# A change to a kernel

A Trainium2 kernel in raw Bass. Each change is traced through the code before it is run; then its result is given, and at the end why.

## The inputs

From the reference program:

~~~python
D_MODEL = 1024
BATCH = 1
SEQ = 512
DEPTH = 2
N_A_LAYERS = DEPTH // 2
N_B_LAYERS = DEPTH - N_A_LAYERS
CONV_WIDTH = 3
D_FF = 2816
N_HEADS = 8
QK_NOPE_DIM = 128
QK_ROPE_DIM = 64
V_HEAD_DIM = 128
Q_LORA_RANK = 512
KV_LORA_RANK = 256
ROPE_THETA = 10000.0
RMS_EPS = 1e-6
Q_BLOCK = 128
DEPTH_2 = 1
HEAD_DIM = 64
A_GROUPS = 4
A_WIDTH = A_GROUPS * HEAD_DIM
CHUNK = 128
B_HEADS = 6
B_WIDTH = B_HEADS * HEAD_DIM
DIL_PAIRS = ((128, 1), (512, 4), (2048, 16))
C_HEADS_PER_GROUP = 2
C_GROUPS = len(DIL_PAIRS)
C_HEADS = C_GROUPS * C_HEADS_PER_GROUP
C_WIDTH = C_HEADS * HEAD_DIM
C_DILATIONS = tuple(d for (w, d) in DIL_PAIRS for _ in range(C_HEADS_PER_GROUP))
N_OFFSETS = DIL_PAIRS[0][0] // DIL_PAIRS[0][1] + 1
MIX_WIDTH = A_WIDTH + B_WIDTH + C_WIDTH
IN_WIDTH = 2 * A_WIDTH + 3 * B_WIDTH + 3 * C_WIDTH
EPS = 1e-6
N_MOD = 6
_drawn_inputs = setup_inputs
def setup_inputs(seed=0):
    out = dict(first_inputs(seed))
    for name, value in second_inputs(seed + 1).items():
        if name != "x":
            out[name + "_2"] = value
    return out
def setup_inputs(seed=0):
    import zlib
    import numpy as np
    out = dict(_drawn_inputs(seed))
    spreads = {}
    factors = {'b_mix_norm': 8.0,
     'b_q_norm': 8.0,
     'kv_in_norm': 8.0,
     'kv_norm': 8.0,
     'ffn_norm': 2.939,
     'g_sgu_2': 5.374,
     'conv_b_2': 4.281,
     'b_sp_2': 2.811}
    for name, (base, spread) in spreads.items():
        noise = np.random.default_rng([zlib.crc32(name.encode()), seed]).standard_normal(out[name].shape)
        drawn = base * np.exp(spread * noise) if base else spread * noise
        out[name] = __import__('jax').numpy.asarray(drawn.astype(out[name].dtype))
    for name, factor in factors.items():
        out[name] = (out[name] * factor).astype(out[name].dtype)
    return out
~~~

## The kernel

This version passes the check below. Parts that the changes do not touch are left out, as marked.

~~~python
from contextlib import ExitStack
import numpy as np
import concourse.bass as bass
from concourse import mybir
F32 = mybir.dt.float32
F32R = mybir.dt.float32r
I32 = mybir.dt.int32
BF16 = mybir.dt.bfloat16
ACT = mybir.ActivationFunctionType
ALU = mybir.AluOpType
AX_X = mybir.AxisListType.X
P = 128
D = 1024
KD = D // P
S = 512
D_FF = 2816
FF = D_FF // P
HEADS = 8
# ... lines 19 to 24 left out
HD = 64
A_W, B_W, C_W = 256, 384, 384
GROUPS = A_W // HD
B_HEADS = B_W // HD
QK_SCALE = HD ** -0.5
# ... lines 30 to 75 left out
def build(nc, w_tiles, ada_tiles, c_in, x_in, vec_in, const_in, rope_in, mask1_in, mask2_in, gsgu_in, wsp_in, pos_in, out):
    T0, M0, DONE_T, DONE_M = schedule()
# ... lines 78 to 81 left out
    with ctx:
        def sb(name, shape, dt=F32, stack=ctx):
            return stack.enter_context(nc.sbuf_tensor(name, shape, dt))
# ... lines 85 to 87 left out
        XH = sb("XH", [P, KD, S], F32R)
        XL = sb("XL", [P, KD, S], F32R)
# ... lines 90 to 109 left out
        st = ExitStack()
# ... lines 111 to 116 left out
        st = ExitStack()
        HH = sb("HH", [P, FF, S], F32R, st)
        HL = sb("HL", [P, FF, S], F32R, st)
# ... lines 120 to 124 left out
        st = ExitStack()
# ... lines 126 to 128 left out
        st = ExitStack()
        KN = sb("KN", [P, HEADS, S], F32, st)
        VT = sb("VT", [P, HEADS, S], F32, st)
# ... lines 132 to 135 left out
        st2 = ExitStack()
        CL = sb("CL", [P, KKV, S], F32, st2)
        CLH = sb("CLH", [P, KKV, S], F32R, st2)
        CLL = sb("CLL", [P, KKV, S], F32R, st2)
# ... lines 140 to 142 left out
        OL = sb("OL", [P, HEADS, S], F32R, st)
        st.close()
        st = ExitStack()
        FT = sb("FT", [P, 12, S], F32, st)
        BV = sb("BV", [P, 4, B_W], F32, st)
        CV0 = sb("CV0", [P, 4, P], F32, st)
        CV12 = sb("CV12", [P, 4, 2 * P], F32, st)
        WS = sb("WS", [P, GROUPS, P], F32, st)
        MK1 = sb("MK1", [P, 4, S], F32, st)
# ... lines 152 to 161 stand in the diff
        ZB = [sb(f"ZB{i}", [P, S], F32, st2) for i in range(6)]
        EB = [sb(f"EB{i}", [P, S], F32, st2) for i in range(3)]
        SP = sb("SP", [P, 8, S], F32, st2)
# ... lines 165 to 174 stand in the diff
        SB = (4, 5, 2, 3)
        ps = [ctx.enter_context(nc.psum_tensor(f"ps{i}", [P, S], F32)) for i in range(8)]
        MIXED = (ps[7], ps[4])
        s_in = {n: sem(f"s_in_{n}") for n in ("x0", "x1", "x2", "x3", "c", "vec", "const", "rope", "gsgu", "wsp", "mask", "pos")}
# ... lines 179 to 181 left out
        s_pe = sem("s_pe")
        s_ev = sem("s_ev")
# ... lines 184 to 211 left out
        s_aux = sem("s_aux")
        s_auxev = sem("s_auxev")
        s_lh = sem("s_lh")
        s_ll = sem("s_ll")
        s_qk = sem("s_qk")
# ... lines 217 to 235 left out
        s_ya = sem("s_ya")
        s_y2h = sem("s_y2h")
        s_y2l = sem("s_y2l")
        s_z = sem("s_z")
        s_zb = sem("s_zb")
        s_ln = sem("s_ln")
        s_sp = sem("s_sp")
        s_r = sem("s_r")
        s_wa = sem("s_wa")
        s_w = sem("s_w")
        s_bo = sem("s_bo")
        s_cz = sem("s_cz")
        s_cm = sem("s_cm")
# ... lines 249 to 252 left out
        s_cc = sem("s_cc")
# ... lines 254 to 260 left out
        def cc(name):
            return cst[:, C[name][0]:C[name][0] + C[name][1]]
        def at(t, i):
            return t[:, i, :] if isinstance(i, int) else t[:, bass.ds(i, 1), :].rearrange("p a b -> p (a b)")
        def f32(ap):
            return ap.bitcast(F32)
# ... lines 267 to 272 left out
        AUX_V, AUX_2 = 0, HEADS
        N_TOK = 2 * (A_W // P) + C_W // P + B_W // P
        AUX_YA = AUX_2 + N_TOK
        BLOCKS_A = 4 * HEADS
        STEPS_B = []
        for i in range(2 * B_HEADS + 2):
            if i < 2 * B_HEADS:
                STEPS_B.append((i // 4 * 2, 3 - i % 4))
# ... lines 281 to 287 stand in the diff
        class Chain:
            def __init__(self, eng, s):
                self.eng, self.s, self.n, self.i, self.per = eng, s, 0, None, 0
            def enter(self, i, per):
# ... lines 292 to 295 left out
            def step(self, ins):
                ins.then_inc(self.s, 1)
                self.n += 1
            def wait(self):
                self.eng.wait_ge(self.s, self.n if self.i is None else self.i * self.per + self.n)
            def link(self, ins):
                self.step(ins)
                self.wait()
# ... lines 304 to 318 left out
        def _(sp):
            def load(t, slot, first=False):
                if not first:
                    sp.wait_ge(s_lo, t - (RAW - 1))
                src = w_tiles[t] if isinstance(t, int) else \
                    w_tiles[bass.ds(t, 1), :, :].rearrange("a p n -> p (a n)")
                sp.dma_start(raw[:, slot, :], src).then_inc(s_raw[slot], 16)
            def load_ada(a, slot, first=False):
                if not first:
                    sp.wait_ge(s_ada, a - (ADA - 1))
                src = ada_tiles[a] if isinstance(a, int) else \
                    ada_tiles[bass.ds(a, 1), :, :].rearrange("a p n -> p (a n)")
                sp.dma_start(ada[:, slot, :], src).then_inc(s_ada_in[slot], 16)
# ... lines 332 to 371 left out
        def _(act):
# ... lines 373 to 482 left out
            for k in range(KQ):
                if k > 1:
                    ahead(T0["DQ"] + k)
                act.wait_ge(s_ev, M0["DQ"] + k + 1)
# ... lines 487 to 490 left out
            for m in range(KQ):
                act.wait_ge(s_nb, NB_Q + m + 1)
                nc.scalar.activation(XH[:, m, :], QL[:, m, :], ACT.Copy, scale=vcol("q_norm", m)).then_inc(s_lh, 1)
# ... lines 494 to 497 left out
            def head_hi(h):
                act.wait_ge(s_pv, 4 * h + 4)
                nc.scalar.activation(OH[:, h, :], ps[h % 2][:, :], ACT.Copy).then_inc(s_oh, 1)
            for a in range(BLOCKS_A + 1):
                if a < BLOCKS_A:
                    L = (a % 4 + 1) * P
# ... lines 504 to 506 left out
                    nc.scalar.activation(PB[a % 4][:, 0:L], ps[SB[a % 4]][:, 0:L], ACT.Exp,
                                         bias=stat[:, 1, a:a + 1], scale=MLA_SCALE,
                                         accum_out=stat[:, 2, a:a + 1]).then_inc(s_p, 1)
                b = a - 1
                if b >= 0:
                    L = (b % 4 + 1) * P
                    act.wait_ge(s_rs, b + 1)
                    nc.scalar.activation(PB[b % 4][:, 0:L], PB[b % 4][:, 0:L], ACT.Copy,
                                         scale=stat[:, 3, b:b + 1]).then_inc(s_pn, 1)
# ... lines 516 to 522 left out
            act.dma_start(MK1[:, :, :], mask1_in).then_inc(s_in["mask"], 16)
            act.dma_start(MK2[:, :], mask2_in).then_inc(s_in["mask"], 16)
# ... lines 525 to 527 left out
            nc.scalar.activation(nt[:, 2:4, :], nt[:, 0:2, :], ACT.Sqrt).then_inc(s_root, 1)
            def modulated(nb0, shift):
                for m in range(KD):
                    act.wait_ge(s_nb, nb0 + m + 1)
# ... lines 532 to 537 stand in the diff
                    act.wait_ge(s_arg, 1)
                    nc.scalar.activation(sin_t[:, :], RA[:, :], ACT.Sin, scale=vcol("sin_sign", 0)).then_inc(s_trig, 1)
                    act.wait_ge(s_arg, 2)
                    nc.scalar.activation(cos_t[:, :], RB[:, :], ACT.Sin).then_inc(s_trig, 1)
                if k == 7:
                    act.wait_ge(s_auxev, AUX_2 + 4)
                    nc.scalar.activation(VV[:, :, :], VV[:, :, :], ACT.Gelu_apprx_tanh).then_inc(s_gelu, 1)
                    nc.scalar.activation(U[:, :, :], U[:, :, :], ACT.Gelu_apprx_tanh).then_inc(s_gelu, 1)
                if k == 9:
# ... lines 547 to 585 stand in the diff
                    act.wait_ge(s_cm, u + 1)
                    nc.scalar.activation(PC[u % 3][:, :], ZC[u % 2][:, :], ACT.Exp, bias=cstat[:, 1, u:u + 1],
                                         accum_out=cstat[:, 2, u:u + 1]).then_inc(s_cp, 1)
                b = u - 1
                if b >= 0:
                    act.wait_ge(s_crs, b + 1)
                    nc.scalar.activation(PC[b % 3][:, :], PC[b % 3][:, :], ACT.Copy, scale=cstat[:, 3, b:b + 1])\
# ... lines 593 to 598 stand in the diff
            token_root(N_F2)
            modulated(NB_F2, 3)
            up(2, "UP2", True)
# ... lines 602 to 604 left out
        def _(dve):
# ... lines 606 to 611 left out
            def add_square(n, m, k):
# ... lines 613 to 615 left out
                v.tensor_tensor(acc[:, :], acc[:, :], SQ[:, k % 2, :], ALU.add).then_inc(s_acc, 1)
            def inverse(n, dst):
                dve.wait_ge(s_root, n + 1)
                v.reciprocal(dst[:, :], dst[:, :]).then_inc(s_rb, 1)
                dve.wait_ge(s_rb, n + 1)
                ch.link(v.memset(acc[:, :], 0.0))
            def lo_half(dst_h, dst_l, src, g, done_h, sem_l):
                dve.wait_ge(*done_h)
                v.scalar_tensor_tensor(dst_l, src, g, f32(dst_h), ALU.mult, ALU.subtract).then_inc(sem_l, 1)
            def product(M, i=0, per=0):
                dve.wait_ge(s_pe, i * per + DONE_M[M])
            def residual(phase, tiles_per_m, e, gname, n, gate=None, beside=None, second=False):
                per = 4 * tiles_per_m
                def body(i):
                    for k in range(4):
                        m, M = i * 4 + k, M0[phase] + k
                        product(M, i, per)
                        bank = ps[M % 4][:, :]
                        if gate is None:
                            ins = v.tensor_tensor(at(X, m), bank, at(X, m), ALU.add)
                        else:
                            g = gm[:, gate, m:m + 1] if isinstance(m, int) else \
                                gm[:, gate, :][:, bass.ds(m, 1)]
                            ins = v.scalar_tensor_tensor(at(X, m), bank, g, at(X, m), ALU.mult, ALU.add)
                        ins.then_inc(s_ev, 1)
# ... lines 641 to 643 left out
                        if second:
                            dve.wait_ge(s_sq2, m + 1)
                            dve.wait_ge(s_acc2, m + 2)
                            v.tensor_tensor(rbl[:, :], rbl[:, :], AT[:, k % 2, :], ALU.add).then_inc(s_acc2, 1)
# ... lines 648 to 654 left out
            def up(f, phase, deferred):
                w = f"ffn_conv{f}"
                zero_pads()
                def body(i):
                    for j in range(2):
                        jj = i * 2 + j
                        for half, (pad, dst) in enumerate(((TG, CG), (TU, CU))):
                            M = M0[phase] + 2 * j + half
                            product(M, i, 4)
                            if deferred:
                                ins = v.tensor_tensor(pad[:, 2:S + 2], ps[M % 4][:, :], rb[:, :], ALU.mult)
# ... lines 666 to 744 left out
            def rope(M, dst, scale=1.0, by=None):
                if ropes[0]:
                    dve.wait_ge(s_qk, ropes[0])
                ropes[0] += 1
                product(M)
                x = ps[M % 4]
                if by is not None:
                    v.tensor_tensor(RA[:, :], x[:, :], by[:, :], ALU.mult).then_inc(s_ev, 1)
                    dve.wait_ge(s_ev, M + 1)
                    x = RA
                for row in range(0, P, 32):
                    other = row ^ 32
                    ch.step(v.scalar_tensor_tensor(RB[row:row + 32, :], x[other:other + 32, :], scale,
                                                   sin_t[other:other + 32, :], ALU.mult, ALU.mult))
                if by is not None:
                    ch.wait()
                ins = v.scalar_tensor_tensor(RA[:, :], x[:, :], scale, cos_t[:, :], ALU.mult, ALU.mult)
                if by is None:
                    ins.then_inc(s_ev, 1)
                    dve.wait_ge(s_ev, M + 1)
                    ch.wait()
                else:
                    ch.link(ins)
                v.tensor_tensor(dst, RA[:, :], RB[:, :], ALU.add).then_inc(s_qk, 1)
# ... lines 769 to 813 left out
            v.tensor_copy(mask16[:, 0, :], cc("ident")).then_inc(s_m16, 1)
# ... lines 815 to 818 left out
            for a in range(BLOCKS_A + 3):
# ... lines 820 to 826 left out
                if 0 <= b:
                    L = (b % 4 + 1) * P
# ... lines 829 to 857 left out
            v.tensor_scalar(nt[:, 1, :], nt[:, 1, :], 1.0 / D, EPS, ALU.mult, ALU.add).then_inc(s_ms, 1)
# ... lines 859 to 864 left out
            def modulated(e, nb0, row, shift, r):
                for m in range(KD + 1):
# ... lines 867 to 871 left out
                    if m >= 1:
                        k = m - 1
                        dve.wait_ge(s_xh, KD * e + k + 1)
                        v.scalar_tensor_tensor(XL[:, k, :], AT[:, k % 2, :],
                                               mod[:, shift * KD + k:shift * KD + k + 1], f32(XH[:, k, :]),
                                               ALU.add, ALU.subtract).then_inc(s_xl, 1)
# ... lines 878 to 892 left out
            def angle(dst, quarter):
                ch.link(v.tensor_scalar(acc[:, :], rbl[:, :], 1.0 / two_pi, quarter, ALU.mult, ALU.add))
                ch.link(v.tensor_scalar(acc[:, :], acc[:, :], magic, None, ALU.add))
                ch.link(v.tensor_scalar(acc[:, :], acc[:, :], -magic, None, ALU.add))
                ch.link(v.scalar_tensor_tensor(dst[:, :], acc[:, :], -part1, rbl[:, :], ALU.mult, ALU.add))
                ch.link(v.scalar_tensor_tensor(dst[:, :], acc[:, :], -part2, dst[:, :], ALU.mult, ALU.add))
                ch.link(v.scalar_tensor_tensor(dst[:, :], acc[:, :], -part3, dst[:, :], ALU.mult, ALU.add))
                ch.link(v.tensor_scalar(dst[:, :], dst[:, :], quarter * two_pi, limit, ALU.add, ALU.min))
                v.tensor_scalar(dst[:, :], dst[:, :], -limit, None, ALU.max).then_inc(s_arg, 1)
            def in_tile(k):
# ... lines 903 to 916 stand in the diff
                aux = AUX_2 + k
                if k < 2:
                    take(aux, VV[:, :, k * P:(k + 1) * P], blocks)
                elif k < 4:
                    take(aux, U[:, :, (k - 2) * P:(k - 1) * P], blocks)
                elif k == 4:
                    take(aux, CV0[:, :, :], blocks)
                elif k < 7:
                    take(aux, CV12[:, :, (k - 5) * P:(k - 4) * P], blocks)
# ... lines 926 to 933 left out
            def v_norm():
# ... lines 935 to 939 left out
                v.tensor_tensor(VN[:, :, :], VN[:, :, :], gsgu[:, :].unsqueeze(1).to_broadcast([P, 4, A_W]),
                                ALU.mult).then_inc(s_vn, 1)
            def gating():
                dve.wait_ge(s_mixed, 1)
                dve.wait_ge(s_gelu, 2)
                for g in range(GROUPS):
                    last = v.scalar_tensor_tensor(
                        YA[:, :, g * HD:(g + 1) * HD],
# ... lines 948 to 953 stand in the diff
                    in_take(k - 1)
                if k < KD:
                    first_result(k)
# ... lines 957 to 959 left out
                if k == 5:
                    angle(RB, 0.25)
                    ch.link(v.memset(acc[:, :], 0.0))
                if k == 8:
                    v_squares()
                if k == 10:
# ... lines 966 to 1026 stand in the diff
                b = u - 1
                if 0 <= b < 8:
                    dve.wait_ge(s_cp, b + 1)
                    v.reciprocal(cstat[:, 3, b:b + 1], cstat[:, 2, b:b + 1]).then_inc(s_crs, 1)
                b = u - 2
                if 0 <= b:
# ... lines 1033 to 1042 stand in the diff
            token_inverse(N_F2)
            ch.link(v.memset(acc[:, :], 0.0))
            dve.wait_ge(s_bc, 3)
            modulated(E_F2, NB_F2, 1, 3, ps[4])
# ... lines 1047 to 1054 left out
        def _(pe):
            mm = nc.tensor.matmul
            def tile_ready(t, i=0, per=0):
                pe.wait_ge(s_lo, i * per + (t + 1))
            def bank_free(M, i=0, per=0):
                if M >= 4:
                    pe.wait_ge(s_ev, i * per + (M - 3))
                elif not isinstance(i, int) or i > 0:
                    pe.wait_ge(s_ev, i * per + (M - 3))
# ... lines 1064 to 1069 left out
            def wide(t, M, i=0, per=0, before=None, src=(XH, XL)):
                tile_ready(t, i, per)
                bank_free(M, i, per)
                for k in range(KD):
                    if before:
                        before(k)
                    last = dot(ps[M % 4][:, :], t, k, src[0][:, k, :], src[1][:, k, :], k == 0, k == KD - 1)
                last.then_inc(s_pe, 1)
            def inputs(e):
                return lambda k: pe.wait_ge(s_xl, KD * e + k + 1)
            def sum_squares(n):
                pe.wait_ge(s_acc, SQ0[n + 1])
                mm(ps[4][:, :], cc("ones"), acc[:, :], start=True, stop=True).then_inc(s_ssum, 1)
            def token_squares(src, col):
                for n in range(4):
                    last = mm(ps[4][:, col + n:col + n + 1], src[:, n * P:(n + 1) * P], cc("ones")[:, 0:1],
                              start=True, stop=True)
                last.then_inc(s_ssum, 1)
            def spread(count, bank, src):
                pe.wait_ge(s_dg, count)
                mm(bank[:, :], cc("ones"), src[:, :], start=True, stop=True).then_inc(s_bc, 1)
# ... lines 1091 to 1116 left out
            def down(f, phase):
                def body(i):
                    for k in range(4):
                        M = M0[phase] + k
                        bank_free(M, i, 4)
                        for j in range(3):
# ... lines 1123 to 1126 left out
                            for b in range(n):
                                c = BLK * j + b
                                last = dot(ps[M % 4][:, :], t, b, HH[:, c, :], HL[:, c, :], c == 0, c == FF - 1)
# ... lines 1130 to 1133 left out
            def turn(aux, M, strided=False):
# ... lines 1135 to 1137 left out
                for n in range(4):
                    src = AT[:, aux % 2, n::4] if strided else AT[:, aux % 2, n * P:(n + 1) * P]
                    last = nc.tensor.transpose(ps[5 + aux % 2][:, n * P:(n + 1) * P], src, cc("ident"))
# ... lines 1141 to 1149 left out
            for t in range(HEADS // 2):
                tile_ready(T0["UKV"] + t)
                for j in range(4):
                    M = M0["UKV"] + 4 * t + j
                    bank_free(M)
                    for k in range(KKV):
                        if t == 0 and j == 0:
                            pe.wait_ge(s_ll, k + 1)
                        last = dot(ps[M % 4][:, :], T0["UKV"] + t, 2 * j + k, CLH[:, k, :], CLL[:, k, :],
# ... lines 1159 to 1165 left out
            for t in range(6):
                tile_ready(T0["UQ"] + t)
                for j in range(2):
                    M = M0["UQ"] + 2 * t + j
                    bank_free(M)
                    for k in range(KQ):
                        if t == 0 and j == 0:
                            pe.wait_ge(s_ll, KKV + k + 1)
                        last = dot(ps[M % 4][:, :], T0["UQ"] + t, KQ * j + k, XH[:, k, :], XL[:, k, :],
                                   k == 0, k == KQ - 1)
                    last.then_inc(s_pe, 1)
# ... lines 1177 to 1179 left out
            pe.wait_ge(s_qk, 1 + HEADS // 2)
            pe.wait_ge(s_ev, M0["WO"])
            pe.wait_ge(s_m16, 2)
            for a in range(BLOCKS_A + 4):
                if a < BLOCKS_A:
                    h, qb = a // 4, a % 4
                    L, half = (qb + 1) * P, h % 2 * HD
                    bank = ps[SB[a % 4]]
# ... lines 1188 to 1190 left out
                    mm(bank[:, L - P:L], mask16[:, 0, :], mask16[:, 1, :], start=False, stop=False,
                       skip_group_check=True)
# ... lines 1193 to 1195 left out
                if 0 <= b < BLOCKS_A:
# ... lines 1197 to 1199 left out
                    for kb in range(b % 4 + 1):
                        last = nc.tensor.transpose(ps[6 + b % 2][:, kb * P:(kb + 1) * P],
                                                   PB[b % 4][:, kb * P:(kb + 1) * P], cc("ident"))
                    last.then_inc(s_pt, 1)
                b = a - 4
                if 0 <= b:
# ... lines 1206 to 1209 left out
                    for kb in range(qb + 1):
                        last = mm(ps[h % 2][:, qb * P:(qb + 1) * P], VT[:, h, kb * P:(kb + 1) * P],
                                  AT[:, b % 2, kb * P:(kb + 1) * P], start=kb == 0, stop=kb == qb)
                    last.then_inc(s_pv, 1)
            pe.wait_ge(s_ol, HEADS)
# ... lines 1215 to 1217 left out
            pe.wait_ge(s_acc, SQ0[N_FIN + 1])
            token_squares(acc, 0)
            pe.wait_ge(s_acc2, KD + 2)
            token_squares(rbl, 4)
# ... lines 1222 to 1227 stand in the diff
                    turn(aux, M, strided=k in (5, 6))
            for k in range(n_in):
                wide(T0["IN2"] + k, M0["IN2"] + k, before=inputs(E_M2) if k == 0 else None)
                if k >= 1:
                    second_trip(k - 1)
                if k == 12:
                    pe.wait_ge(s_ws, 1)
                    pe.wait_ge(s_vn, 1)
                    for g in range(GROUPS):
                        last = mm(MIXED[g // 2][:, (g % 2) * 256:(g % 2) * 256 + 256]
# ... lines 1238 to 1303 stand in the diff
                if 0 <= b:
                    r, half = b // 2, b % 2 * HD
# ... lines 1306 to 1312 stand in the diff
                    for g in (1, 2):
                        last = mm(dst[half:half + HD, g * P:(g + 1) * P],
                                  CV12[:, r, (g - 1) * P + half:(g - 1) * P + half + HD],
                                  PCT[b % 2][:, (3 + g) * P:(4 + g) * P], start=True, stop=True)
                    last.then_inc(s_co, 1)
            pe.wait_ge(s_y2l, 9)
            out_product("OUT2", (XH, XL), lambda k: None)
# ... lines 1320 to 1327 left out
def constants():
# ... lines 1329 to 1343 left out
    rope = np.stack([np.cos(ang).T[row], np.sin(ang).T[row] * sign[:, None]]).astype(np.float32)
# ... lines 1345 to 1354 left out
def kernel(**inputs):
# ... lines 1356 to 1358 left out
    const, rope, mask1, mask2, inv2, sign = constants()
# ... lines 1360 to 1384 left out
    def interleave(*starts):
        firsts, n = starts[:-1], starts[-1]
        return np.concatenate([np.arange(f + j * P, f + (j + 1) * P) for j in range(n) for f in firsts])
    hw = np.arange(NOPE + ROPE)
    uq_cols = np.concatenate([h * (NOPE + ROPE) + hw[NOPE:] for h in range(HEADS)]
                             + [h * (NOPE + ROPE) + hw[:NOPE] for h in range(HEADS)])
# ... lines 1391 to 1397 stand in the diff
        tiles(a["a_w_out"][0]), tiles(a["ffn_w_up"][0], up_cols), tiles(a["ffn_w_down"][0]),
        tiles(a["w_dkv"], dkv_cols), tiles(a["b_w_dq"][0]), tiles(a["w_ukv"]), tiles(a["b_w_uq"][0], uq_cols),
        tiles(a["b_w_o"][0]), tiles(a["ffn_w_up"][1], up_cols), tiles(a["ffn_w_down"][1]),
        tiles(a["w_in_2"][0], in2_cols), tiles(a["w_out_2"][0]), tiles(a["w_up_2"][0], up_cols),
# ... lines 1402 to 1421 left out
~~~

## The check

Each version is built for the chip and then run in the instruction-level simulator with its race detector on. The run must end, and the outputs must be finite and agree with the reference within bounds. A version can fail by a data race, a semaphore race, a deadlock, NaN or inf, wrong values, a read of memory that it has not written, or a refusal by the build. The simulator fills memory that was never written with NaN and refuses most reads of bytes that still belong to an earlier tile.

## Change 1, to the kernel above

~~~diff
--- before.py
+++ after.py
@@ -152,10 +152,15 @@
         MK2 = sb("MK2", [P, 2 * P], F32, st)
         posi = sb("posi", [P, S], I32, st)
         st2 = ExitStack()
+        YA = sb("YA", [P, 4, A_W], F32, st2)
+        st2.close()
+        ZC = [sb(f"ZC{i}", [P, S + 2 * P], F32, st) for i in range(2)]
+        PC = [sb("PC0", [P, S + 2 * P], F32, st)]
+        cstat = sb("cstat", [P, 4, 8], F32, st)
+        st2 = ExitStack()
         U = sb("U", [P, 4, A_W], F32, st2)
         VV = sb("VV", [P, 4, A_W], F32, st2)
         VN = sb("VN", [P, 4, A_W], F32, st2)
-        YA = sb("YA", [P, 4, A_W], F32, st2)
         vst = sb("vst", [P, 3, 4 * GROUPS], F32, st2)
         st2.close()
         st2 = ExitStack()
@@ -165,10 +170,8 @@
         WT = [sb(f"WT{i}", [P, S], F32, st2) for i in range(3)]
         st2.close()
         st2 = ExitStack()
-        ZC = [sb(f"ZC{i}", [P, S + 2 * P], F32, st2) for i in range(2)]
-        PC = [sb(f"PC{i}", [P, S + 2 * P], F32, st2) for i in range(3)]
+        PC += [sb(f"PC{i}", [P, S + 2 * P], F32, st2) for i in (1, 2)]
         PCT = [sb(f"PCT{i}", [P, S + 2 * P], F32, st2) for i in range(2)]
-        cstat = sb("cstat", [P, 4, 8], F32, st2)
         st2.close()
         st.close()
         PB = [SQ[:, 0, :], SQ[:, 1, :], RA[:, :], RB[:, :]]
@@ -281,7 +284,13 @@
             if i >= 2:
                 STEPS_B.append(((i - 2) // 4 * 2 + 1, 3 - (i - 2) % 4))
         BLOCKS_B = len(STEPS_B)
-        Z_BANK = (0, 1, 4)
+        BESIDE = 6
+        KEYS_AT = N_TOK + 2 * (B_W // P)
+        BANK_R = (5, 6)
+        BANK_B = (7, 3, 2)
+        def z_bank(b):
+            return 4 if b < BESIDE else (4, 0, 1)[b % 3]
+        BANKS_Z, BANKS_T, BANK_C = ((0, 1), (4, 3)), (5, 6), (7, 2)
         def before_b(b):
             return max((c for c in range(b) if (STEPS_B[c][0] - STEPS_B[b][0]) % 2 == 0), default=None)
         PAIR_END = [max(b for b, (h, kb) in enumerate(STEPS_B) if h // 2 == c) for c in range(B_HEADS // 2)]
@@ -532,6 +541,29 @@
                     nc.scalar.activation(XH[:, m, :], AT[:, m % 2, :], ACT.Identity,
                                          bias=mod[:, shift * KD + m:shift * KD + m + 1]).then_inc(s_xh, 1)
             modulated(NB_M2, 0)
+            def weight(b):
+                N = S - STEPS_B[b][1] * P
+                if b >= 3:
+                    act.wait_ge(s_bo, b - 2)
+                act.wait_ge(s_wa, b + 1)
+                nc.scalar.activation(WT[b % 3][:, 0:N], ZB[b % 6][:, 0:N], ACT.Exp).then_inc(s_w, 1)
+            def pair_hi(c):
+                act.wait_ge(s_bo, PAIR_END[c] + 1)
+                nc.scalar.activation(XH[:, 2 + c, :], ps[BANK_B[c]][:, :], ACT.Copy).then_inc(s_y2h, 1)
+            def stick(b):
+                if b < BLOCKS_B:
+                    N = S - STEPS_B[b][1] * P
+                    if b >= 3:
+                        act.wait_ge(s_sp, b - 2)
+                    act.wait_ge(s_zb, b + 1)
+                    E = EB[b % 3][:, 0:N]
+                    ch.link(nc.scalar.activation(E, ZB[b % 6][:, 0:N], ACT.Abs))
+                    ch.link(nc.scalar.activation(E, E, ACT.Exp, scale=-1.0))
+                    nc.scalar.activation(E, E, ACT.Ln, bias=1.0).then_inc(s_ln, 1)
+                if b >= 4:
+                    weight(b - 4)
+                if b - 6 in PAIR_END[:-1]:
+                    pair_hi(PAIR_END.index(b - 6))
             for k in range(22):
                 ahead(T0["IN2"] + k)
                 if k == 6:
@@ -547,39 +579,16 @@
                     act.wait_ge(s_vs, 1)
                     nc.scalar.activation(vst[:, 1, :], vst[:, 0, :], ACT.Sqrt, bias=epsc[:, :], scale=1.0 / HD)\
                         .then_inc(s_vr, 1)
-            for c in range(A_W // P):
-                act.wait_ge(s_aux, AUX_YA + c + 1)
-                nc.scalar.activation(XH[:, c, :], ps[5 + (AUX_YA + c) % 2][:, :], ACT.Copy).then_inc(s_y2h, 1)
-            nc.scalar.preload_act_table_set("natural_log_exp_and_others")
-            def weight(b):
-                N = S - STEPS_B[b][1] * P
-                if b >= 3:
-                    act.wait_ge(s_bo, b - 2)
-                act.wait_ge(s_wa, b + 1)
-                nc.scalar.activation(WT[b % 3][:, 0:N], ZB[b % 6][:, 0:N], ACT.Exp).then_inc(s_w, 1)
-            def pair_hi(c):
-                act.wait_ge(s_bo, PAIR_END[c] + 1)
-                nc.scalar.activation(XH[:, 2 + c, :], ps[7 - c % 2][:, :], ACT.Copy).then_inc(s_y2h, 1)
-            for b in range(BLOCKS_B + 4):
-                if b < BLOCKS_B:
-                    N = S - STEPS_B[b][1] * P
-                    if b >= 3:
-                        act.wait_ge(s_sp, b - 2)
-                    act.wait_ge(s_zb, b + 1)
-                    E = EB[b % 3][:, 0:N]
-                    ch.link(nc.scalar.activation(E, ZB[b % 6][:, 0:N], ACT.Abs))
-                    ch.link(nc.scalar.activation(E, E, ACT.Exp, scale=-1.0))
-                    nc.scalar.activation(E, E, ACT.Ln, bias=1.0).then_inc(s_ln, 1)
-                if b >= 4:
-                    weight(b - 4)
-                if b - 6 in PAIR_END[:-1]:
-                    pair_hi(PAIR_END.index(b - 6))
-            pair_hi(B_HEADS // 2 - 1)
+                if k == KEYS_AT:
+                    nc.scalar.preload_act_table_set("natural_log_exp_and_others")
+                if k >= KEYS_AT:
+                    stick(k - KEYS_AT)
             def class_hi(r):
                 act.wait_ge(s_co, 2 * r + 2)
-                nc.scalar.activation(XH[:, 5:8, r::4], ps[6 + r % 2][:, 0:3 * P].rearrange("p (c q) -> p c q", c=3),
+                nc.scalar.activation(XH[:, 5:8, r::4],
+                                     ps[BANK_C[r % 2]][:, 0:3 * P].rearrange("p (c q) -> p c q", c=3),
                                      ACT.Copy).then_inc(s_y2h, 1)
-            for u in range(9):
+            def window(u):
                 if u < 8:
                     if u >= 3:
                         act.wait_ge(s_ct, u - 2)
@@ -593,6 +602,15 @@
                         .then_inc(s_cn, 1)
                 if u % 2 == 1 and u >= 5:
                     class_hi((u - 5) // 2)
+            for c in range(A_W // P):
+                act.wait_ge(s_aux, AUX_YA + c + 1)
+                nc.scalar.activation(XH[:, c, :], ps[2 + c][:, :], ACT.Copy).then_inc(s_y2h, 1)
+            for b in range(BESIDE, BLOCKS_B + 4):
+                stick(b)
+            window(0)
+            pair_hi(B_HEADS // 2 - 1)
+            for u in range(1, 9):
+                window(u)
             class_hi(2)
             class_hi(3)
             residual("OUT2", 1, None, N_F2)
@@ -903,14 +921,14 @@
                 M, aux = M0["IN2"] + k, AUX_2 + k
                 if k < N_TOK:
                     to_aux(aux, M)
-                elif k < N_TOK + 6:
-                    if k == N_TOK:
+                elif k < KEYS_AT:
+                    product(M)
+                    v.tensor_scalar(FT[:, k - N_TOK + 6, :], ps[M % 4][:, :], QK_SCALE if k < N_TOK + 3 else 1.0, None,
+                                    ALU.mult).then_inc(s_ev, 1)
+                else:
+                    if k == KEYS_AT:
                         dve.wait_ge(s_trig, 2)
-                    rope(M, FT[:, k - N_TOK, :], scale=QK_SCALE if k < N_TOK + 3 else 1.0)
-                else:
-                    product(M)
-                    v.tensor_scalar(FT[:, k - N_TOK, :], ps[M % 4][:, :], QK_SCALE if k < N_TOK + 9 else 1.0, None,
-                                    ALU.mult).then_inc(s_ev, 1)
+                    rope(M, FT[:, k - KEYS_AT, :], scale=QK_SCALE if k < KEYS_AT + 3 else 1.0)
             def blocks(bank):
                 return bank[:, :].rearrange("p (n f) -> p n f", n=4)
             def in_take(k):
@@ -948,6 +966,43 @@
                         MIXED[g // 2][:, (g % 2) * 256:(g % 2) * 256 + 256].rearrange("p (n c) -> p n c", n=4),
                         vcol("b_sp", g), U[:, :, g * HD:(g + 1) * HD], ALU.add, ALU.mult)
                 last.then_inc(s_ya, 1)
+            def logits(b):
+                N = S - STEPS_B[b][1] * P
+                dve.wait_ge(s_z, b + 1)
+                if b >= 6:
+                    dve.wait_ge(s_w, b - 5)
+                v.tensor_copy(ZB[b % 6][:, 0:N], ps[z_bank(b)][:, 0:N]).then_inc(s_zb, 1)
+            def softplus(b):
+                kb = STEPS_B[b][1]
+                N = S - kb * P
+                sp = SP[:, b % 8, :]
+                dve.wait_ge(s_ln, b + 1)
+                if b >= 8:
+                    dve.wait_ge(s_r, b - 5)
+                ch.link(v.scalar_tensor_tensor(sp[:, kb * P:S], ZB[b % 6][:, 0:N], 0.0, EB[b % 3][:, 0:N],
+                                               ALU.max, ALU.add))
+                v.tensor_tensor(sp[:, kb * P:kb * P + P], sp[:, kb * P:kb * P + P], cc("strict"), ALU.mult)\
+                    .then_inc(s_sp, 1)
+            def exponent(b):
+                h, kb = STEPS_B[b]
+                N = S - kb * P
+                Z = ZB[b % 6]
+                dve.wait_ge(s_r, b + 1)
+                ch.link(v.tensor_tensor(Z[:, 0:N], Z[:, 0:N], ps[BANK_R[h % 2]][:, kb * P:S], ALU.subtract))
+                v.tensor_tensor(Z[:, 0:P], Z[:, 0:P], cc("strict_neg"), ALU.add).then_inc(s_wa, 1)
+            def pair_lo(c):
+                dve.wait_ge(s_y2h, 2 + c + 1)
+                v.tensor_tensor(XL[:, 2 + c, :], ps[BANK_B[c]][:, :], f32(XH[:, 2 + c, :]), ALU.subtract)\
+                    .then_inc(s_y2l, 1)
+            def stick(b):
+                if b < BLOCKS_B:
+                    logits(b)
+                if 0 <= b - 1 < BLOCKS_B:
+                    softplus(b - 1)
+                if b >= 4:
+                    exponent(b - 4)
+                if b - 7 in PAIR_END[:-1]:
+                    pair_lo(PAIR_END.index(b - 7))
             for k in range(22):
                 in_tile(k)
                 if k >= 1:
@@ -966,61 +1021,22 @@
                     v_norm()
                 if k == 14:
                     gating()
-            for c in range(A_W // P):
-                dve.wait_ge(s_y2h, c + 1)
-                v.tensor_tensor(XL[:, c, :], ps[5 + (AUX_YA + c) % 2][:, :], f32(XH[:, c, :]), ALU.subtract)\
-                    .then_inc(s_y2l, 1)
-            def logits(b):
-                N = S - STEPS_B[b][1] * P
-                dve.wait_ge(s_z, b + 1)
-                if b >= 6:
-                    dve.wait_ge(s_w, b - 5)
-                v.tensor_copy(ZB[b % 6][:, 0:N], ps[Z_BANK[b % 3]][:, 0:N]).then_inc(s_zb, 1)
-            def softplus(b):
-                kb = STEPS_B[b][1]
-                N = S - kb * P
-                sp = SP[:, b % 8, :]
-                dve.wait_ge(s_ln, b + 1)
-                if b >= 8:
-                    dve.wait_ge(s_r, b - 5)
-                ch.link(v.scalar_tensor_tensor(sp[:, kb * P:S], ZB[b % 6][:, 0:N], 0.0, EB[b % 3][:, 0:N],
-                                               ALU.max, ALU.add))
-                v.tensor_tensor(sp[:, kb * P:kb * P + P], sp[:, kb * P:kb * P + P], cc("strict"), ALU.mult)\
-                    .then_inc(s_sp, 1)
-            def exponent(b):
-                h, kb = STEPS_B[b]
-                N = S - kb * P
-                Z = ZB[b % 6]
-                dve.wait_ge(s_r, b + 1)
-                ch.link(v.tensor_tensor(Z[:, 0:N], Z[:, 0:N], ps[2 + h % 2][:, kb * P:S], ALU.subtract))
-                v.tensor_tensor(Z[:, 0:P], Z[:, 0:P], cc("strict_neg"), ALU.add).then_inc(s_wa, 1)
-            def pair_lo(c):
-                dve.wait_ge(s_y2h, 2 + c + 1)
-                v.tensor_tensor(XL[:, 2 + c, :], ps[7 - c % 2][:, :], f32(XH[:, 2 + c, :]), ALU.subtract)\
-                    .then_inc(s_y2l, 1)
-            for b in range(BLOCKS_B + 4):
-                if b < BLOCKS_B:
-                    logits(b)
-                if 0 <= b - 1 < BLOCKS_B:
-                    softplus(b - 1)
-                if b >= 4:
-                    exponent(b - 4)
-                if b - 7 in PAIR_END[:-1]:
-                    pair_lo(PAIR_END.index(b - 7))
-            pair_lo(B_HEADS // 2 - 1)
+                if k >= KEYS_AT:
+                    stick(k - KEYS_AT)
             dve.wait_ge(s_in["mask"], 32)
             def class_lo(r):
                 dve.wait_ge(s_y2h, 5 + r + 1)
-                v.tensor_tensor(XL[:, 5:8, r::4], ps[6 + r % 2][:, 0:3 * P].rearrange("p (c q) -> p c q", c=3),
+                v.tensor_tensor(XL[:, 5:8, r::4], ps[BANK_C[r % 2]][:, 0:3 * P].rearrange("p (c q) -> p c q", c=3),
                                 f32(XH[:, 5:8, r::4]), ALU.subtract).then_inc(s_y2l, 1)
-            for u in range(8 + 2):
+            def window(u):
                 if u < 8:
                     r = u // 2
                     dve.wait_ge(s_cz, u + 1)
                     if u >= 2:
                         dve.wait_ge(s_cp, u - 1)
-                    ch.step(v.tensor_tensor(ZC[u % 2][:, 0:S], ps[u % 2][:, :], MK1[:, r, :], ALU.add))
-                    ch.link(v.tensor_tensor(ZC[u % 2][:, S:S + 2 * P], ps[2 + u % 2][:, 0:2 * P], MK2[:, :], ALU.add))
+                    ch.step(v.tensor_tensor(ZC[u % 2][:, 0:S], ps[BANKS_Z[u % 2][0]][:, :], MK1[:, r, :], ALU.add))
+                    ch.link(v.tensor_tensor(ZC[u % 2][:, S:S + 2 * P], ps[BANKS_Z[u % 2][1]][:, 0:2 * P], MK2[:, :],
+                                            ALU.add))
                     ch.link(v.reduce_max(cstat[:, 0, u:u + 1], ZC[u % 2][:, :], AX_X))
                     v.tensor_scalar(cstat[:, 1, u:u + 1], cstat[:, 0, u:u + 1], -1.0, None, ALU.mult)\
                         .then_inc(s_cm, 1)
@@ -1033,10 +1049,22 @@
                     dve.wait_ge(s_ct, b + 1)
                     if b >= 2:
                         dve.wait_ge(s_co, b - 1)
-                    ch.step(v.tensor_copy(PCT[b % 2][:, 0:S], ps[4][:, :]))
-                    v.tensor_copy(PCT[b % 2][:, S:S + 2 * P], ps[5][:, 0:2 * P]).then_inc(s_cc, 1)
+                    ch.step(v.tensor_copy(PCT[b % 2][:, 0:S], ps[BANKS_T[0]][:, :]))
+                    v.tensor_copy(PCT[b % 2][:, S:S + 2 * P], ps[BANKS_T[1]][:, 0:2 * P]).then_inc(s_cc, 1)
                 if u % 2 == 0 and u >= 6:
                     class_lo((u - 6) // 2)
+            for b in range(BESIDE, BLOCKS_B + 4):
+                stick(b)
+                if b == BESIDE:
+                    for c in range(A_W // P):
+                        dve.wait_ge(s_y2h, c + 1)
+                        v.tensor_tensor(XL[:, c, :], ps[2 + c][:, :], f32(XH[:, c, :]), ALU.subtract)\
+                            .then_inc(s_y2l, 1)
+                if b == BLOCKS_B + 2:
+                    window(0)
+            pair_lo(B_HEADS // 2 - 1)
+            for u in range(1, 8 + 2):
+                window(u)
             class_lo(2)
             class_lo(3)
             residual("OUT2", 1, None, None, N_F2, gate=2)
@@ -1222,6 +1250,56 @@
             spread(1, ps[4], RA)
             spread(2, ps[7], RB)
             n_in = 22
+            def gated():
+                pe.wait_ge(s_ya, 1)
+                for c in range(A_W // P):
+                    for n in range(4):
+                        last = nc.tensor.transpose(ps[2 + c][:, n * P:(n + 1) * P], YA[:, n, c * P:(c + 1) * P],
+                                                   cc("ident"))
+                    last.then_inc(s_aux, 1)
+            def stick(b):
+                if b < BLOCKS_B:
+                    h, kb = STEPS_B[b]
+                    N, half = S - kb * P, h % 2 * HD
+                    old = b - 1 if b <= BESIDE else b - 3
+                    if old >= 0:
+                        pe.wait_ge(s_zb, old + 1)
+                    mm(ps[z_bank(b)][:, 0:N], FT[half:half + HD, 9 + h // 2, kb * P:(kb + 1) * P],
+                       FT[half:half + HD, 6 + h // 2, kb * P:S], start=True, stop=True).then_inc(s_z, 1)
+                c = b - 3
+                if 0 <= c < BLOCKS_B:
+                    h, kb = STEPS_B[c]
+                    bank, sp, last_c = ps[BANK_R[h % 2]], SP[:, c % 8, :], before_b(c)
+                    pe.wait_ge(s_sp, c + 1)
+                    if last_c is not None:
+                        pe.wait_ge(s_wa, last_c + 1)
+                    elif c == 0:
+                        pe.wait_ge(s_auxev, AUX_YA)
+                    mid = (kb + 1) * P
+                    if kb < 3:
+                        mm(bank[:, mid:S], cc("strict"), SP[:, last_c % 8, mid:S], start=False, stop=True,
+                           skip_group_check=True)
+                        mm(bank[:, mid:S], cc("tri"), sp[:, mid:S], start=False, stop=True, skip_group_check=True)
+                    mm(bank[:, kb * P:mid], cc("tri"), sp[:, kb * P:mid], start=True, stop=True,
+                       skip_group_check=True).then_inc(s_r, 1)
+                c = b - 5
+                if 0 <= c:
+                    h, kb = STEPS_B[c]
+                    half = h % 2 * HD
+                    pe.wait_ge(s_w, c + 1)
+                    if h == 2 and kb == 3:
+                        pe.wait_ge(s_y2l, 2)
+                    mm(ps[BANK_B[h // 2]][half:half + HD, kb * P:S], BV[:, kb, h * HD:(h + 1) * HD],
+                       WT[c % 3][:, 0:S - kb * P], start=kb == 3, stop=True, skip_group_check=True)\
+                        .then_inc(s_bo, 1)
+            def window_logits(u):
+                r, half = u // 2, u % 2 * HD
+                z1, z2 = ps[BANKS_Z[u % 2][0]], ps[BANKS_Z[u % 2][1]]
+                mm(z1[:, :], FT[half:half + HD, 0, r::4], FT[half:half + HD, 3, :], start=True, stop=True)
+                for g in (1, 2):
+                    last = mm(z2[:, (g - 1) * P:g * P], FT[half:half + HD, g, r::4],
+                              FT[half:half + HD, 3 + g, r::4], start=True, stop=True)
+                last.then_inc(s_cz, 1)
             def second_trip(k):
                 aux, M = AUX_2 + k, M0["IN2"] + k
                 if k < N_TOK:
@@ -1238,66 +1316,30 @@
                                   .rearrange("p (n c) -> p n c", n=4),
                                   WS[:, g, :], VN[:, :, g * HD:(g + 1) * HD], start=True, stop=True)
                     last.then_inc(s_mixed, 1)
-            pe.wait_ge(s_ya, 1)
-            for c in range(A_W // P):
-                aux = AUX_YA + c
-                pe.wait_ge(s_auxev, aux - 1 if c == 0 else AUX_YA)
-                for n in range(4):
-                    last = nc.tensor.transpose(ps[5 + aux % 2][:, n * P:(n + 1) * P], YA[:, n, c * P:(c + 1) * P],
-                                               cc("ident"))
-                last.then_inc(s_aux, 1)
+                if k >= KEYS_AT:
+                    stick(k - KEYS_AT)
             pe.wait_ge(s_ev, M0["IN2"] + n_in)
-            for b in range(BLOCKS_B + 5):
-                if b < BLOCKS_B:
-                    h, kb = STEPS_B[b]
-                    N, half = S - kb * P, h % 2 * HD
-                    if b >= 3:
-                        pe.wait_ge(s_zb, b - 2)
-                    mm(ps[Z_BANK[b % 3]][:, 0:N], FT[half:half + HD, 9 + h // 2, kb * P:(kb + 1) * P],
-                       FT[half:half + HD, 6 + h // 2, kb * P:S], start=True, stop=True).then_inc(s_z, 1)
-                c = b - 3
-                if 0 <= c < BLOCKS_B:
-                    h, kb = STEPS_B[c]
-                    bank, sp, last_c = ps[2 + h % 2], SP[:, c % 8, :], before_b(c)
-                    pe.wait_ge(s_sp, c + 1)
-                    if last_c is not None:
-                        pe.wait_ge(s_wa, last_c + 1)
-                    mid = (kb + 1) * P
-                    if kb < 3:
-                        mm(bank[:, mid:S], cc("strict"), SP[:, last_c % 8, mid:S], start=False, stop=True,
-                           skip_group_check=True)
-                        mm(bank[:, mid:S], cc("tri"), sp[:, mid:S], start=False, stop=True, skip_group_check=True)
-                    mm(bank[:, kb * P:mid], cc("tri"), sp[:, kb * P:mid], start=True, stop=True,
-                       skip_group_check=True).then_inc(s_r, 1)
-                c = b - 5
-                if 0 <= c:
-                    h, kb = STEPS_B[c]
-                    half = h % 2 * HD
-                    pe.wait_ge(s_w, c + 1)
-                    if kb == 3 and h in (2, 4):
-                        pe.wait_ge(s_y2l, 2 if h == 2 else 3)
-                    mm(ps[7 - h // 2 % 2][half:half + HD, kb * P:S], BV[:, kb, h * HD:(h + 1) * HD],
-                       WT[c % 3][:, 0:S - kb * P], start=kb == 3, stop=True, skip_group_check=True)\
-                        .then_inc(s_bo, 1)
-            pe.wait_ge(s_qk, 1 + HEADS // 2 + 2 * (C_W // P))
-            pe.wait_ge(s_wa, BLOCKS_B)
-            for u in range(8 + 3):
+            gated()
+            for b in range(BESIDE, BLOCKS_B + 5):
+                stick(b)
+                if b == BLOCKS_B + 1:
+                    pe.wait_ge(s_qk, 1 + HEADS // 2 + 2 * (C_W // P))
+                    pe.wait_ge(s_zb, BLOCKS_B)
+                    window_logits(0)
+                if b == BLOCKS_B + 3:
+                    pe.wait_ge(s_y2l, 4)
+                    window_logits(1)
+            for u in range(2, 8 + 3):
                 if u < 8:
-                    r, half = u // 2, u % 2 * HD
-                    if u >= 2:
-                        pe.wait_ge(s_cm, u - 1)
-                    mm(ps[u % 2][:, :], FT[half:half + HD, 0, r::4], FT[half:half + HD, 3, :], start=True, stop=True)
-                    for g in (1, 2):
-                        last = mm(ps[2 + u % 2][:, (g - 1) * P:g * P], FT[half:half + HD, g, r::4],
-                                  FT[half:half + HD, 3 + g, r::4], start=True, stop=True)
-                    last.then_inc(s_cz, 1)
+                    pe.wait_ge(s_cm, u - 1)
+                    window_logits(u)
                 b = u - 2
                 if 0 <= b < 8:
                     pe.wait_ge(s_cn, b + 1)
                     if b >= 1:
                         pe.wait_ge(s_cc, b)
                     for n in range(6):
-                        last = nc.tensor.transpose(ps[4 + n // 4][:, n % 4 * P:(n % 4 + 1) * P],
+                        last = nc.tensor.transpose(ps[BANKS_T[n // 4]][:, n % 4 * P:(n % 4 + 1) * P],
                                                    PC[b % 3][:, n * P:(n + 1) * P], cc("ident"))
                     last.then_inc(s_ct, 1)
                 b = u - 3
@@ -1306,7 +1348,7 @@
                     pe.wait_ge(s_cc, b + 1)
                     if b % 2 == 0:
                         pe.wait_ge(s_y2l, 4 + r)
-                    dst = ps[6 + r % 2]
+                    dst = ps[BANK_C[r % 2]]
                     for kb in range(4):
                         mm(dst[half:half + HD, 0:P], CV0[:, kb, half:half + HD], PCT[b % 2][:, kb * P:(kb + 1) * P],
                            start=kb == 0, stop=kb == 3)
@@ -1391,7 +1433,7 @@
     dkv_cols = np.concatenate([np.arange(KV_LORA + ROPE), KV_LORA + np.arange(ROPE)])
     offs = np.cumsum([0, A_W, A_W, B_W, B_W, B_W, C_W, C_W, C_W])
     a_u, a_v, b_q, b_k, b_v, c_q, c_k, c_v = [np.arange(offs[i], offs[i + 1]) for i in range(8)]
-    in2_cols = np.concatenate([a_v, a_u, c_v, b_v, c_q, c_k, b_q, b_k])
+    in2_cols = np.concatenate([a_v, a_u, c_v, b_v, b_q, b_k, c_q, c_k])
     up_cols = interleave(0, D_FF, FF)
     w_all = np.ascontiguousarray(np.concatenate([
         tiles(a["a_w_in"][0], interleave(D, 2 * D, KD)), tiles(a["a_w_in"][0], np.arange(D)),
~~~

### Trace

1. Hunks in order.
 - Allocation: `YA` moves first and is closed. `ZC`, `PC0` and `cstat` take its place in `st`, `U/VV/VN/vst` follow, and `PC1/PC2/PCT` stay in the later `st2`.
 - Constants: `BESIDE=6`, `KEYS_AT`, and bank maps for Z, R, B, T and C.
 - ACT: `stick(0..5)` runs inside the 22-tile loop; `window(0)` precedes the last `pair_hi`.
 - DVE `in_tile`: b_q/b_k go first, into FT 6..11, and rope tiles come last, into FT 0..5.
 - DVE: `stick` in the loop, `window(0)` at `BLOCKS_B + 2`.
 - PE: `gated()` on ps[2], ps[3]; `stick` in the loop; window logits 0 and 1 early; the old `pe.wait_ge(s_ya, 1)` moves into `gated()`.
 - Host: `in2_cols` is reordered.

2. Column numbers. N_TOK = 2·2+3+3 = 10, so KEYS_AT = 10+6 = 16. Tiles k=10..12 are b_q and k=13..15 are b_k, written to `FT[:, k - N_TOK + 6, :]`, that is 6..8 and 9..11. Tiles 16..21 are c_q, c_k, roped into 0..5. `k < N_TOK + 3` scales b_q and `k < KEYS_AT + 3` scales c_q. The host order agrees, so values are right here.

3. SBUF overlays. YA is 4096 bytes; ZC0 and ZC1 are 3072 each, so YA lies under ZC0 and the first 1024 bytes of ZC1. The first ZC write is DVE `window(0)`. Before it, DVE waited `s_y2h` 2 for the `gated()` transposes' results, so YA's readers are finished. U, VV and VN (12 KiB) lie under ZB0..5, and vst under EB0. DVE writes ZB0 at k=16, after gating at k=14 and after `s_mixed`, which covers PE's read of VN. ACT writes EB only after `s_zb`. PC1, PC2, PCT0 and PCT1 are again 12 KiB, exactly ZB; their first writer is ACT `window(1)`, after `s_cm` 2, which DVE gives after every exponent. ACT's own weights precede it. PC0 lies outside that region, so `window(0)` may overlap the last weights.

4. PE loop, first stick trip. At k=16 the PE runs `wide(T0["IN2"] + 16, M0["IN2"] + 16)`, then `second_trip(15)`, which does nothing because 15 ≥ N_TOK, then `stick(0)`. STEPS_B[0] = (0, 3), so N=128. `old = b - 1` = -1, so no wait is issued. The matmul reads `FT[half:half + HD, 9 + h // 2, ...]` = FT[9] and FT[6], and writes `ps[z_bank(0)]` = ps[4]. Which wait orders these?

5. FT[9] first. Tile k=13 writes it and increments `s_ev`; rope's `dve.wait_ge(s_ev, M + 1)` shows that product M brings the count to M+1. So FT[9] needs s_ev ≥ M0+14. The latest wait on PE is `bank_free`: `pe.wait_ge(s_ev, i * per + (M - 3))` with M = M0+16, which is M0+13. That covers tiles up to k=12 only. FT[6] (k=10) is covered; FT[9] is one short. The wait for M0+22 comes after the loop.

6. ps[4] next. `MIXED = (ps[7], ps[4])`. PE writes it at k=12; DVE reads it in `gating()` at k=14, after evicting tile 14, and reports `s_ya`. With s_ev ≥ M0+13 PE knows only that tile 12 is evicted. The former kernel put `pe.wait_ge(s_ya, 1)` before its Z matmuls; here that wait stands in `gated()`, after six stick trips. So the start=True write of stick(0) and the gating read of ps[4] have no edge through these waits. They use the same bank and quadrants on two engines, which the Trainium skill's PSUM page calls a collision, needing a semaphore guard by bank.

7. Could another wait carry the order? `tile_ready` waits `s_lo`. Its producer is in left-out lines. The printed DVE loop (`in_tile`, `in_take`, `first_result`, angles, norms, gating) shows no weight-half work. The printed ACT waits before stick(0) are `s_arg`, `s_auxev`, `s_vs`, none later than tile 9's work. `s_mixed` goes from PE to DVE, the wrong direction. Nothing printed closes step 5 or step 6. In time the gap is generous, since a wide tile is many 512-column matmuls against one eviction. That makes a stale value unlikely, but it is no ordering.

8. Later trips. stick(1) waits `s_zb` 1, issued by DVE after in_tile(16) and gating, so FT[10], FT[11], ps[4] and ps[7] are ordered from there. b=6: bank 4, old=5. b=7: bank 0, old=4. b=9: bank 4, old=6, waiting `s_zb` 7, correct. R banks 5 and 6 wait `s_auxev` AUX_YA at c=0. The first write of BANK_B[0]=7 is at b=5 after `s_w` 1, well behind gating.

9. Deadlock in the loop? PE b=3 waits `s_sp` 1, from DVE stick(1) at k=17; b=5 waits `s_w` 1, from ACT stick(4) at k=20, which needs `s_wa` 1 from DVE stick(4), which needs `s_r` 1 from PE b=3. Every product needed is already issued, so no cycle appears there.

10. Tail. BLOCKS_B = 24, PAIR_END = 9, 17, 23. `gated()` fills ps[2], ps[3]; pair 1 on bank 3 waits `s_y2l` 2, and pair 2 on bank 2 follows. PE b=25 waits `s_zb` 24 and writes window 0 on banks 0 and 1. DVE reads them at b=26. PE b=27 waits `s_y2l` 4, from pair_lo(1) at DVE b=24 after pair_hi(1) at ACT b=23; `s_bo` 18 came at PE b=22. Window 1 then takes banks 4 and 3. PE b=28 waits `s_w` 24, whose DVE source is stick(27), after `window(0)`, which waits only earlier PE work. No cycle.

11. Window banks. Transposes on 5 and 6 wait `s_cn` 1, given after DVE's `window(1)` and so after all R reads. Class r=0 on bank 7 waits `s_y2l` 4; r=1 on bank 2 waits 5, which is pair 2's low half; r=2 waits 6, class_lo(0). These counts close.

12. Weighing. The tail and overlays hold; the first in-loop stick does not. It lacks the eviction of tile 13 and the gating read of ps[4]. A detector working from semaphore order should report these first; only a left-out `s_lo` chain through DVE, or a detector that looks at actual times, would let the version through. The forecast is a data race, with matching values otherwise.

Verdict before the run: it fails with a data race (chance of passing: 30 in 100).

### Result

The version failed with a data race.

~~~text
RaceCondition: Single-core race (core 0)
READ(FT) without proper synchronization with prior op WRITE(FT) which is DVE instruction #1013, but this READ is only synchronized with DVE instructions through #1012.
Prior Instruction I-4127 : DVE TensorScalarPtr wait:S[s_pe]>=225 out=[dt.float32@FT_set+4608:[[6144, 128], [1, 512]]] in=[dt.float32@ps0_set:[[512, 128], [1, 512]], 1] op0=AluOpType.mult reverse0=False op1=AluOpType.bypass reverse1=False apply_transpose=False is_tensor_scalar_addr=False is_scalar_tensor_tensor=False is_tensor_tensor_scan=False negate_second_output=False  update:S[s_ev]++1
Current Instruction I-8289 :  PE Matmult out=[dt.float32@ps4_set:[[512, 128], [1, 128]]] in=[dt.float32@FT_set+3456:[[6144, 64], [1, 128]], dt.float32@FT_set+4992:[[6144, 64], [1, 128]]] start_tensor_calc=True stop_tensor_calc=True tile_size=(64, 128) tile_position=(0, 0)  update:S[s_z]++1
~~~

## Trying a fix

Step 5 found it. The WRITE at `FT_set+4608` is FT[9] of tile k=13, DVE #1013. The READ at `FT_set+4992` is the first `stick` matmul, synchronized only through #1012. Step 6's gating read of `ps[4]` needs the same mending.

~~~diff
--- before.py
+++ after.py
@@ -1262,4 +1262,7 @@
                     h, kb = STEPS_B[b]
                     N, half = S - kb * P, h % 2 * HD
+                    if b == 0:
+                        pe.wait_ge(s_ev, M0["IN2"] + N_TOK + 4)
+                        pe.wait_ge(s_ya, 1)
                     old = b - 1 if b <= BESIDE else b - 3
                     if old >= 0:
~~~

The first added wait counts tile 13's eviction and the second follows the gating read of `ps[4]`; heads 0 and 1 read only FT[6] and FT[9]. DVE reaches gating at k=14 with products and `s_mixed` already issued by the PE, so no cycle appears. Later counts and overlays were retraced and close. What remains is a second race hidden in left-out lines or in the moved tail. Chance of passing: 85 in 100.

The patched version passed the check.

The run confirms that the two waits at `b == 0` close the reported race, and the full check passes; the patched version was not run on a chip. The patch is a real cure. It gives up the overlap of the first `stick` matmul with `gating()`. By the DVE's order `s_ya` 1 already follows tile 13's eviction, so moving that wait out of `gated()` to this place would do; neither wait was tested alone.

## Why change 1 failed

The rule is that an operand written on another engine needs a wait, direct or through a chain of waits, that can pass only after that write; the Trainium skill's overview says that engines synchronize only through semaphores. Before the change, `pe.wait_ge(s_ev, M0["IN2"] + n_in)` and `pe.wait_ge(s_ya, 1)` both stood ahead of the key matmuls. On a chip nothing forbids a stale FT[9], though the eviction would have to lag more than three wide tiles; that is not run.

The trace in hindsight. The forecast before the first run was right, by the right cause. Step 5 decided it: a wait for M0+13 against the M0+14 that FT[9] needs. Recounted and holding: KEYS_AT 16, PAIR_END 9, 17, 23, the bank maps and the `s_y2l` counts of 4, 5 and 6.

Step 6's second fault, the ps[4] read in `gating()`, is not in the message. By the code the failing version has it. The patched version does not, because it waits for `s_ya` 1 before `stick(0)` writes that bank.

Step 7 rested on left-out lines for `s_lo`. The message settles that no hidden chain ordered FT[9]. It also ends step 12's doubt about a detector that looks at actual times.

To carry over. When consumers move up into a producer loop ahead of its closing wait, recount what the in-loop bank wait proves: with four rotating banks it lags by several tiles, so the first moved matmul needs to be ordered after the write of its newest operand and after its output bank's last reader. One wait is enough where it comes after both.
